# A change to a kernel

A Trainium2 kernel in raw Bass. Each change is traced through the code before it is run; then its result is given, and at the end why.

## The inputs

From the reference program:

~~~python
D_MODEL = 2048
BATCH = 1
SEQ = 512
DEPTH = 1
DEC_BATCH = 8
DEC_SEQ = 4
PAST_LEN = 4096
PAGE_SIZE = 128
HEAD_DIM = 128
N_META = 16
H_ATT = D_MODEL // 256
H_CONV = D_MODEL // 512
H_MLSTM = D_MODEL // 512
D_ATT = H_ATT * HEAD_DIM
D_CONV = H_CONV * HEAD_DIM
D_MLSTM = H_MLSTM * HEAD_DIM
D_MIX = D_ATT + D_CONV + D_MLSTM
CONV_WIDTH = 3
D_FF = 4 * D_MODEL
Q_BLOCK = 128
CHUNK = 128
D_IN = 3 * D_ATT + 3 * D_CONV + 4 * D_MLSTM + 2 * H_MLSTM
ALPHA = (2 * DEPTH) ** 0.25
BETA_INIT = (8 * DEPTH) ** -0.25
SB_SCALE = HEAD_DIM ** -0.5
SB_BIAS_INIT = -6.0
MLSTM_K_SCALE = HEAD_DIM ** -0.5
LN_EPS = 1e-5
RMS_EPS = 1e-6
kernel_name = 'hymba_sb_conv_mlstm_step'
_drawn_inputs = setup_inputs
def setup_inputs(seed: int = 0) -> dict:
    key = jax.random.key(seed)
    ks = jax.random.split(key, 23)
    f32 = jnp.float32
    n_pages = PAST_LEN // PAGE_SIZE
    n_phys = (DEC_BATCH * n_pages * 5) // 4
    def nrm(k, shape, scale=1.0):
        return jax.random.normal(k, shape, f32) * scale
    page_table = jax.random.permutation(ks[4], n_phys)[: DEC_BATCH * n_pages]
    page_table = page_table.reshape(DEC_BATCH, n_pages).astype(jnp.int32)
    return {
        'x_prompt': nrm(ks[0], (BATCH, SEQ, D_MODEL)),
        'x_sample': nrm(ks[1], (DEC_BATCH, DEC_SEQ, D_MODEL)),
        'cache_k': nrm(ks[2], (DEPTH, n_phys, PAGE_SIZE, H_ATT, HEAD_DIM)),
        'cache_v': nrm(ks[3], (DEPTH, n_phys, PAGE_SIZE, H_ATT, HEAD_DIM)),
        'page_table': page_table,
        'state_conv': nrm(ks[5], (DEPTH, DEC_BATCH, CONV_WIDTH - 1, D_CONV)),
        'state_C': nrm(ks[6], (DEPTH, DEC_BATCH, H_MLSTM, HEAD_DIM, HEAD_DIM), 0.1),
        'state_n': nrm(ks[7], (DEPTH, DEC_BATCH, H_MLSTM, HEAD_DIM), 0.1),
        'state_m': nrm(ks[8], (DEPTH, DEC_BATCH, H_MLSTM)),
        'meta_tokens': nrm(ks[9], (N_META, D_MODEL)),
        'w_in': nrm(ks[10], (DEPTH, D_MODEL, D_IN), D_MODEL ** -0.5),
        'sb_bias': SB_BIAS_INIT + nrm(ks[22], (DEPTH, H_ATT), 0.1),
        'conv_w': nrm(ks[11], (DEPTH, CONV_WIDTH, D_CONV), CONV_WIDTH ** -0.5),
        'b_i': nrm(ks[12], (DEPTH, H_MLSTM), 0.1),
        'b_f': 3.0 + nrm(ks[13], (DEPTH, H_MLSTM), 0.5),
        'g_mix': 1.0 + nrm(ks[14], (DEPTH, D_MIX), 0.05),
        'w_out': nrm(ks[15], (DEPTH, D_MIX, D_MODEL), BETA_INIT * D_MIX ** -0.5),
        'ln1_g': 1.0 + nrm(ks[16], (DEPTH, D_MODEL), 0.05),
        'ln1_b': nrm(ks[17], (DEPTH, D_MODEL), 0.02),
        'w_up': nrm(ks[18], (DEPTH, D_MODEL, D_FF), D_MODEL ** -0.5),
        'w_down': nrm(ks[19], (DEPTH, D_FF, D_MODEL), BETA_INIT * D_FF ** -0.5),
        'ln2_g': 1.0 + nrm(ks[20], (DEPTH, D_MODEL), 0.05),
        'ln2_b': nrm(ks[21], (DEPTH, D_MODEL), 0.02),
    }
def setup_inputs(seed=0):
    import zlib
    import numpy as np
    out = dict(_drawn_inputs(seed))
    spreads = {}
    factors = {'ln1_b': 2.687, 'ln2_b': 2.772}
    for name, (base, spread) in spreads.items():
        noise = np.random.default_rng([zlib.crc32(name.encode()), seed]).standard_normal(out[name].shape)
        drawn = base * np.exp(spread * noise) if base else spread * noise
        out[name] = __import__('jax').numpy.asarray(drawn.astype(out[name].dtype))
    for name, factor in factors.items():
        out[name] = (out[name] * factor).astype(out[name].dtype)
    return out
~~~

## The kernel

This version passes the check below. Parts that the changes do not touch are left out, as marked.

~~~python
from contextlib import ExitStack
import concourse.bass as bass
from concourse import mybir
F32 = mybir.dt.float32
F32R = mybir.dt.float32r
I32 = mybir.dt.int32
ALU = mybir.AluOpType
ACT = mybir.ActivationFunctionType
P = 128
D = 2048
KT = D // P
KH = KT // 2
NMETA, SEQ = 16, 512
TP = NMETA + SEQ
NB, NQ = 8, 4
NS = NB * NQ
T = TP + NS
HALF = T // 2
NTT = 5
TAIL = T - 4 * P
# ... lines 21 to 24 left out
HA, HC, HM = 8, 4, 4
HD = 128
NPAGE, PAGE = 32, 128
DFF = 4 * D
SCALE = HD ** -0.5
# ... lines 30 to 34 left out
U_MQ, U_MK, U_MV, U_MO = (3 * HA + 3 * HC + i * HM for i in range(4))
U_GATE = U_MO + HM
COL_GATE = U_GATE * HD
class Chain:
    def __init__(self, eng, sem, base=0):
        self.eng, self.sem, self.base, self.n = eng, sem, base, 0
    def __call__(self, ins):
        self.n += 1
        ins.then_inc(self.sem, 1)
        self.eng.wait_ge(self.sem, self.base + self.n)
# ... lines 45 to 58 left out
NSTEP = 8
# ... lines 60 to 102 left out
def phase_project(nc, dram, keep):
# ... lines 104 to 108 left out
    with ExitStack() as ctx:
        def sb(name, shape, dt=F32):
            return ctx.enter_context(nc.sbuf_tensor("prj_" + name, shape, dt))
        def sem(name):
            keep["prj_sems"].append(nc.alloc_semaphore("prj_" + name))
            return keep["prj_sems"][-1]
# ... lines 115 to 130 left out
        dec8, bias8 = cols[0:NB, 2 * NTT * HM:2 * NTT * HM + HM], cols[:, 2 * NTT * HM + HM:2 * NTT * HM + HM + HA]
# ... lines 132 to 146 left out
        S = ps("S", [P, 2, 512])
        O, X = ps("O", [P, 512]), ps("X", [P, 512])
        BANKS = [G[:, i, :] for i in range(4)] + [S[:, 0, :], S[:, 1, :], O[:, :], X[:, :]]
        x_in = [sem(f"x_in{i}") for i in range(NTT)]
        raw_full = [sem(f"raw_full{i}") for i in range(RAW)]
        stored = [sem(f"stored{i}") for i in range(STAGE)]
        k_in = [sem(f"k_in{i}") for i in range(2)]
        v_in = [sem(f"v_in{i}") for i in range(VR)]
        (x_ps, xh_done, xl_done, scratch_out, hi_done, lo_done, unit0_done, chunk_done, evac_done, consts, small_in, pages_in,
         table_in, kt_done, q_done, qk_done, p_done, dve, a_done, aT_ps, aT_done, av_done, o_copied, oT_ps,
         o_taken, gate_in, gate_dve, gate_act, gate_ps, gate_out, att_in) = (sem(x) for x in (
             "x_ps xh_done xl_done scratch_out hi_done lo_done unit0_done chunk_done evac_done consts small_in pages_in "
             "table_in kt_done q_done qk_done p_done dve a_done aT_ps aT_done av_done o_copied oT_ps "
             "o_taken gate_in gate_dve gate_act gate_ps gate_out att_in").split())
        v_in += [sem(f"v_last{i}") for i in range(EXTRA)]
# ... lines 162 to 184 left out
        def _(sp):
# ... lines 186 to 188 left out
            for t, (t0, r) in enumerate(TT):
# ... lines 190 to 192 left out
                elif t < 4:
# ... lines 194 to 197 left out
            def load_v(m):
                if value_before(m) is not None:
                    sp.wait_ge(av_done, value_before(m) + 1)
                elif m >= LAST:
# ... lines 202 to 217 left out
            def load_heads():
                sp.wait_ge(kt_done, NB * NSTEP)
                sp.dma_start(bias8, every_partition(dram["sb_bias"], HA)).then_inc(att_in, 16)
# ... lines 221 to 261 left out
        def _(po):
            G_ = nc.gpsimd
# ... lines 264 to 273 left out
            for quarter in range(4):
                ins = G_.iota(lane[32 * quarter:32 * (quarter + 1), :], pattern=[[0, NB * NSTEP]], base=0, channel_multiplier=1)
            ins.then_inc(consts, 1)
# ... lines 277 to 282 left out
            with nc.allow_non_contiguous_dma("128 words"):
                bias = dram["sb_bias"]
                for j in range(NJ):
                    for w in range(4):
                        for g in range(2):
                            row = 32 * j + 8 * w + NQ * g
                            po.dma_start(brow[row:row + NQ, :], bass.AP(bias.tensor, bias.offset + 2 * j + g, [[0, NQ], [1, 1]]))\
# ... lines 290 to 321 left out
        def _(pe):
# ... lines 323 to 365 left out
            def scores(k):
# ... lines 367 to 370 left out
                if s % 4 == 0 and b > 0:
                    pe.wait_ge(p_done, 2 * b - 1 + s // 4)
# ... lines 373 to 408 left out
            def turn_gates():
                pe.wait_ge(p_done, 2 * NB)
# ... lines 411 to 434 left out
        def _(ac):
# ... lines 436 to 443 left out
            for x in stage:
                A(x[:, 0:NMETA], ident[:, 0:NMETA], ACT.Copy, scale=0.0)
# ... lines 446 to 451 left out
            def evac(u):
# ... lines 453 to 464 left out
                if U_MO <= u < U_GATE:
                    ins = A(out, banks, ACT.Sigmoid)
                else:
                    ins = A(out, banks, ACT.Copy, scale=(SCALE if U_MK <= u < U_MV else 1.0))
                ins.then_inc(evac_done, 1)
# ... lines 470 to 473 left out
            def queries(b):
# ... lines 475 to 479 left out
                for quarter in range(4):
                    for db in range(4):
# ... lines 482 to 484 left out
                        ins = A(out, qs[32 * db:32 * (db + 1), :, NQ * b:NQ * (b + 1)].rearrange("p (j g) q -> p j g q", g=2), ACT.Copy)
                ins.then_inc(q_done, 1)
            def probabilities(b, half):
# ... lines 488 to 492 left out
                A(prob[:, 512 * half:512 * (half + 1)].rearrange("p (s i r) -> p s r i", s=4, r=NR),
                  S[:, half, :].rearrange("p (s r i) -> p s r i", s=4, r=NR), ACT.Sigmoid, bias=brow[:, 0:1], scale=SCALE).then_inc(p_done, 1)
# ... lines 495 to 505 left out
            for k in range(-QCHUNK, NSLOT):
# ... lines 507 to 532 left out
                if k == TAIL_SLOT + 3:
# ... lines 534 to 536 left out
                    A(x1, lf, ACT.Ln, bias=1.0).then_inc(gate_act, 1)
                if k == TAIL_SLOT + 4:
                    ac.wait_ge(gate_dve, 2)
                    A(drop, m_run, ACT.Exp, scale=-1.0)
# ... lines 541 to 544 left out
        def _(dv):
# ... lines 546 to 569 left out
            def kept(b, half):
                dv.wait_ge(p_done, 2 * b + half + 1)
                out = left[:, 1:513] if half else left[:, 513:1025]
                step(V.tensor_scalar(out, prob[:, 512 * half:512 * (half + 1)][:, ::-1], -1.0, 1.0, ALU.mult, ALU.add))
            def stick(b):
                kept(b, 1)
# ... lines 576 to 583 left out
            def take_output(b):
                dv.wait_ge(oT_ps, b + 1)
                for g in range(2):
                    src = X[:, g * HD:(g + 1) * HD].rearrange("p (j c) -> p j c", j=NJ)[:, :, NQ * g:NQ * (g + 1)]
                    ins = V.tensor_copy(o_dec[:, g:HA:2, NQ * b:NQ * (b + 1)], src)
                ins.then_inc(o_taken, 1)
# ... lines 590 to 599 left out
            def gates_scanned():
# ... lines 601 to 616 left out
                for q in range(NQ):
                    ins = V.tensor_tensor(f[:, q:NS:NQ], seg(fade, q), m0, ALU.add)
                ins.then_inc(gate_dve, 1)
# ... lines 620 to 625 left out
            for k in range(-QCHUNK, NSLOT):
# ... lines 627 to 636 left out
                if s == 5 and 0 <= b < NB:
                    kept(b, 0)
# ... lines 639 to 642 left out
                if k == TAIL_SLOT + 6:
                    gate_columns()
            take_output(NB - 1)
def phase_mix(nc, dram, keep, rest):
    ident, ones, o_dec, g_mix, hT = keep["ident"], keep["ones"], keep["o_dec"], keep["g_mix"], keep["hT"]
    w_raw, wh0, wl0 = rest["raw"], rest["wh0"], rest["wl0"]
    prj = dram["prj_scratch"]
    with ExitStack() as ctx:
        def sb(name, shape, dt=F32):
            return ctx.enter_context(nc.sbuf_tensor("mix_" + name, shape, dt))
        def sem(name):
            return ctx.enter_context(nc.semaphore("mix_" + name))
        def ps(name, shape):
            return ctx.enter_context(nc.psum_tensor("mix_" + name, shape, F32))
        att = [[sb(f"att{s}{j}", [P, T]) for j in range(3)] for s in range(2)]
        heads = keep["heads"] + [att[h % 2] for h in range(2, HA)]
        cnv = [[sb(f"cnv{s}{j}", [P, T]) for j in range(3)] for s in range(2)]
        mls = [[sb(f"mls{s}{j}", [P, T]) for j in range(4)] for s in range(2)]
        kvn = [sb(f"kvn{i}", [P, 2, NTT, HD]) for i in range(2)]
        shared = sb("shared", [P, 6 * T + 1 + 8 * P])
        prob = [shared[:, i * T:(i + 1) * T] for i in range(2)]
        left = shared[:, 3 * T:4 * T + 1]
        attn = [shared[:, (4 + i) * T + 1:(5 + i) * T + 1] for i in range(2)] + [shared[:, 2 * T:3 * T]]
        attnT = [shared[:, 6 * T + 1 + 4 * P * i:6 * T + 1 + 4 * P * (i + 1)].rearrange("p (k n) -> p k n", k=4) for i in range(2)]
        attnT4 = sb("attnT4", [P, NTT, TAIL])
        own = sb("own", [P, NS])
        not_prompt = keep["not_prompt"]
        unseen, unseen_tail = sb("unseen", [P, P], F32R), sb("unseen_tail", [TAIL, TAIL], F32R)
        mask_le, mask_tail_le = sb("mask_le", [P, P]), sb("mask_tail_le", [TAIL, TAIL])
        tn = sb("tn", [TAIL, HA])
        cols = sb("cols", [P, 2 * NTT * HM + HM + HA])
        b_col, e_col = (cols[:, i * NTT * HM:(i + 1) * NTT * HM].rearrange("p (t m) -> p t m", t=NTT) for i in range(2))
        dec8, bias8 = cols[0:NB, 2 * NTT * HM:2 * NTT * HM + HM], cols[:, 2 * NTT * HM + HM:2 * NTT * HM + HM + HA]
        gap_col, bias_not = sb("gap_col", [TAIL, 1]), sb("bias_not", [P, HA])
        bias_tail, bias_tail_not = sb("bias_tail", [TAIL, HA]), sb("bias_tail_not", [TAIL, HA])
        convw = sb("convw", [P, HC, 3])
        cnew = sb("cnew", [P, HC, 2 + 2 * NB])
        cout = sb("cout", [2 + 2 * NB, HC * HD])
        n0nat = sb("n0nat", [NB, HM, HD])
        n0T = sb("n0T", [P, HM, NB])
        csT = sb("csT", [P, HC, 2 * NB])
        cstate = sb("cstate", [2 * NB, HC * HD])
        sext = sb("sext", [P, NB * (2 + NQ)])
        uext, y = sb("uext", [P, T]), sb("y", [P, T])
        qsc = sb("qsc", [P, NB, TAIL])
        c0 = [sb(f"c0{i}", [P, NB, HD]) for i in range(2)]
        c0T = sb("c0T", [P, NB, HD + 1])
        m_row, sbc = sb("m_row", [P, HM, T]), sb("sbc", [P, HM, NS])
        wide = [TP, TP - P, TP - 2 * P, TP - 3 * P, TAIL]
        first = [sum(wide[0:k]) for k in range(NTT)]
        w_all = [shared[:, i * sum(wide):(i + 1) * sum(wide)] for i in range(2)]
        ws_all = shared[:, 2 * sum(wide):3 * sum(wide)]
        w = [[x[:, first[k]:first[k] + wide[k]] for k in range(NTT)] for x in w_all]
        ws = [ws_all[:, first[k]:first[k] + wide[k]] for k in range(NTT)]
        vn = [sb(f"vn{i}", [P, NTT, HD + 1]) for i in range(2)]
        kn = [kvn[i][:, 1, :, :] for i in range(2)]
        hn, vwp = kvn[0][:, 0, :, :], kvn[1][:, 0, :, :]
        vws = sb("vws", [TAIL, NB, HD])
        dens, inv = sb("dens", [P, NTT]), sb("inv", [P, NTT])
        cpr, npr, nsm = sb("cpr", [P, HD]), sb("npr", [1, HD]), sb("nsm", [NB, HD])
        sq = [x[:, 0:TM] for x in att[0] + att[1]] + [m_row[:, i, 0:TM] for i in range(HM)] + [x[:, 0:TM] for x in mls[0][2:4]]
        sd, rs = [mls[0][0][:, 0:HALF_M], keep["sd_late"]], mls[0][1][:, 0:HALF_M]
        pick = sb("pick", [P, 63])
        ident_r = sb("ident_r", [P, P], F32R)
        rs_hi, rs_lo = sb("rs_hi", [P, HALF_M], F32R), sb("rs_lo", [P, HALF_M], F32R)
        eps = sb("eps", [P, 1])
# ... lines 709 to 714 stand in the diff
        H4 = G[0][:, 1, 2 * (HD + 1):2 * (HD + 1) + TAIL]
        SCORE = [B4[:, 0:512], B6[:, 0:wide[1]], B4[:, 0:wide[2]], B5[:, 0:wide[3]], B5[:, 64:64 + TAIL]]
        att_in = [sem(f"att_in{i}") for i in range(2)]
        cnv_in = [sem(f"cnv_in{i}") for i in range(2)]
        c0_in = [sem(f"c0_in{i}") for i in range(2)]
        kv_out = [sem(f"kv_out{i}") for i in range(2)]
        mls_in = [sem(f"mls_in{i}") for i in range(2)]
        (small_in, state_in, consts, w_in, state_ps, state_taken, cols_taken, rows_in, kvT_done, kv_act, s_done, p_done, a_done,
         aT_ps, aT_done, o_ps, o_free, tail_done, dve, act, pool, cnew_ps, cout_done, conv_done,
         c0_ps, c0_copied, sml_ps, w_done, qsc_done, num_ps, den_done, hn_done, h_ps, h_done, vw_done,
         cp_ps, cs_ps, head_done, e_arg, e_done, m_out, sq_done, sq_ps, sd_done, rs_done, bc_ps,
         norm_done, w_hi0, unseen_done) = (sem(x) for x in (
             "small_in state_in consts w_in state_ps state_taken cols_taken rows_in kvT_done kv_act s_done p_done a_done "
             "aT_ps aT_done o_ps o_free tail_done dve act pool cnew_ps cout_done conv_done "
             "c0_ps c0_copied sml_ps w_done qsc_done num_ps den_done hn_done h_ps h_done vw_done "
             "cp_ps cs_ps head_done e_arg e_done m_out sq_done sq_ps sd_done rs_done bc_ps "
             "norm_done w_hi0 unseen_done").split())
        SPREAD = (G[1][:, 0, :], G[1][:, 1, :], B5, B6)
        SQ_ORDER = (*range(11), 12, 13, 14, 11, 15)
        GROUP_AT = [max(SQ_ORDER.index(h) for h in range(4 * i, 4 * i + 4)) + 1 for i in range(KT // 4)]
        nc.clear_and_free_semaphores(keep["prj_sems"])
        block = ctx.enter_context(nc.Block(no_gpsimd_drain=True))
        HALVES = [slice(0, HALF_M), slice(HALF_M, TM)]
        ORDER = (4, 3, 2, 1, 0)
        ML_ORDER = (0, 4, 1, 2, 3)
        ITEMS = NTT * HA
        @block.sync
        def _(sp):
            sp.dma_start(cstate[:, :], dram["state_conv"][0].rearrange("b j d -> (b j) d")).then_inc(state_in, 16)
            sp.dma_start(n0nat[:, :, :], dram["state_n"][0]).then_inc(state_in, 16)
            def load_att(h):
                if h >= 4:
                    sp.wait_ge(s_done, NTT * (h - 1))
                for j, u in enumerate((U_Q, U_K, U_V)):
                    sp.dma_start(att[h % 2][j][:, :], prj[u + h]).then_inc(att_in[h % 2], 16)
            def load_cnv(c):
                if c >= 2:
                    sp.wait_ge(conv_done, c - 1)
                for j, u in enumerate((U_BC, U_CC, U_XC)):
                    sp.dma_start(cnv[c % 2][j][:, :], prj[u + c]).then_inc(cnv_in[c % 2], 16)
            def load_mls(m):
                if m >= 2:
                    sp.wait_ge(num_ps, m - 1)
                    sp.wait_ge(h_done, m - 1)
                for j, u in enumerate((U_MQ, U_MK, U_MV, U_MO)):
                    sp.dma_start(mls[m % 2][j][:, :], prj[u + m]).then_inc(mls_in[m % 2], 16)
            def load_state(m):
                if m >= 2:
                    sp.wait_ge(m_out, 64 * (m - 1))
                sp.dma_start(c0[m % 2][:, :, :], dram["state_C"][0, :, m].rearrange("b v k -> v b k")).then_inc(c0_in[m % 2], 16)
            for h in range(2, 4):
                load_att(h)
            for m in range(2):
                load_mls(m)
                load_state(m)
            for c in range(2):
                load_cnv(c)
            rows = dram["gate_scratch"]
            for m in range(HM):
                sp.dma_start(m_row[:, m, :], every_partition(rows[m, 0:T], T)).then_inc(rows_in, 16)
                sp.dma_start(sbc[:, m, :], every_partition(rows[m, T:T + NS], NS)).then_inc(rows_in, 16)
            for u in range(2):
                sp.dma_start(w_raw[:, u, :, :], dram["w_out"][0][:, u * P:(u + 1) * P].rearrange("(k p) n -> p k n", p=P))\
                    .then_inc(w_in, 16)
            for h in range(4, HA):
                load_att(h)
            for n in range(2, HM):
                load_cnv(n)
                load_mls(n)
                load_state(n)
            sp.wait_ge(w_in, 32)
        @block.tensor
        def _(pe):
            mm, tr = nc.tensor.matmul, nc.tensor.transpose
            def turn_states():
                pe.wait_ge(state_in, 32)
                for c in range(HC):
                    tr(B7[:, 128 + c * 2 * NB:128 + (c + 1) * 2 * NB], cstate[:, c * P:(c + 1) * P], ident[0:2 * NB, 0:2 * NB])
                for m in range(HM):
                    last = tr(B7[:, 192 + m * NB:192 + (m + 1) * NB], n0nat[:, m, :], ident[0:NB, 0:NB])
                last.then_inc(state_ps, 1)
            def natural(v_T, k_T, v_bank, k_bank, tails):
                for t in range(4):
                    tr(v_bank[:, t * P:(t + 1) * P], v_T[:, t * P:(t + 1) * P], ident[:, :])
                for n, src in enumerate((v_T, k_T)):
                    tr(tails[0:TAIL, n * P:(n + 1) * P], src[:, 4 * P:T], ident[:, :])
                for t in range(4):
                    last = tr(k_bank[:, t * P:(t + 1) * P], k_T[:, t * P:(t + 1) * P], ident[:, :])
                last.then_inc(kvT_done, 1)
            def scores(i):
# ... lines 805 to 824 stand in the diff
                    last = mm(bank[:, w - P:w], ident_r[:, :], unseen[:, :], start=False, stop=True)
                last.then_inc(s_done, 1)
            def turn(i):
                h, n = divmod(i, NTT)
                t = ORDER[n]
                r = TT[t][1]
                pe.wait_ge(a_done, i + 1)
                if i >= 2:
                    pe.wait_ge(aT_done, i - 1)
                if n == 0:
                    pe.wait_ge(kv_act, h + 1)
                    mm(B6[:, 320:320 + NS], along_row(tn[0:TAIL, h:h + 1], P), ident[0:TAIL, NMETA:TAIL], start=True, stop=True)
                for k in range(t + 1):
                    kr = TT[k][1]
                    last = tr(AT[i % 2][0:kr, k * r:(k + 1) * r], attn[i % 3][0:r, k * P:k * P + kr], ident[0:r, 0:r])
                last.then_inc(aT_ps, 1)
            def weigh(i):
                h, n = divmod(i, NTT)
                t = ORDER[n]
                r = TT[t][1]
                pe.wait_ge(aT_done, i + 1)
                if n == 0:
                    pe.wait_ge(kv_act, h + 1)
                if n == 1 and h > 0:
                    pe.wait_ge(o_free, h)
                elif n == 1:
                    pe.wait_ge(state_taken, 1)
                out = B6[:, 256:256 + TAIL] if t == 4 else B7[:, t * P:(t + 1) * P]
                for k in range(t + 1):
                    kr = TT[k][1]
                    aT = attnT4[0:kr, k, :] if t == 4 else attnT[n % 2][0:kr, k, :]
                    last = mm(out, kvn[h % 2][0:kr, 0, k, :], aT, start=(k == 0), stop=(k == t))
                last.then_inc(o_ps, 1)
            for i in range(ITEMS + 3):
                h, n = divmod(i, NTT)
                if i < ITEMS:
                    scores(i)
                if i == 1:
                    turn_states()
                if 0 <= i - 2 < ITEMS:
                    turn(i - 2)
                if i < ITEMS and n == 0:
                    q_T, k_T, v_T = heads[h]
                    if h > 0:
                        pe.wait_ge(tail_done, h)
                    natural(v_T, k_T, KV[0], KV[1], B6)
                if i >= 3:
                    weigh(i - 3)
            pe.wait_ge(o_free, HA)
            pe.wait_ge(tail_done, HA)
            def begin(m):
                q_T, k_T, v_T, o_T = mls[m % 2]
                pe.wait_ge(mls_in[m % 2], 64 * (m // 2 + 1))
                if m > 0:
                    pe.wait_ge(c0_copied, m)
                natural(v_T, k_T, KV[0], KV[1], B6)
            def similar(m, k):
                q_T, k_T, v_T, o_T = mls[m % 2]
                k0, kr = TT[k]
                if k == 0:
                    mm(SCORE[0], k_T[:, 0:P], q_T[:, 0:512], start=True, stop=True)
                    return mm(B5[:, 0:NMETA], k_T[:, 0:P], q_T[:, 512:TP], start=True, stop=True)
                end = T if k == 4 else TP
                return mm(SCORE[k][0:kr, :], k_T[:, k0:k0 + kr], q_T[:, k0:end], start=True, stop=True)
            def turn_state(m):
                pe.wait_ge(c0_in[m % 2], 16 * (m // 2 + 1))
# ... lines 891 to 936 left out
                last.then_inc(cs_ps, 1)
            def pick_heads(i, c):
                pe.wait_ge(sq_done, GROUP_AT[i])
                for j in range(4):
                    last = mm(G[1][32 * j:32 * (j + 1), c, 0:HALF_M], pick[:, 31 - i:63 - i],
                              sq[(4 * i + j) % len(sq)][:, c * HALF_M:(c + 1) * HALF_M], start=(i == 0), stop=(i == KT // 4 - 1))
                if c == 1:
                    last.then_inc(sq_ps, 1)
            for m in range(HM):
                begin(m)
                similar(m, 0)
                similar(m, 4).then_inc(sml_ps, 1)
                if m > 0:
                    turn_head(m - 1)
                pe.wait_ge(kv_act, HA + m + 1)
                similar(m, 1).then_inc(sml_ps, 1)
                if m > 0:
                    update_prompt(m - 1)
                pe.wait_ge(w_done, NTT * m + 1)
                similar(m, 2).then_inc(sml_ps, 1)
                pe.wait_ge(w_done, NTT * m + 2)
                similar(m, 3).then_inc(sml_ps, 1)
                if m > 0:
                    update_samples(m - 1)
                turn_state(m)
                if m == HM - 1:
                    pe.wait_ge(consts, 5)
                    pe.wait_ge(c0_copied, HM)
                    for c in range(2):
                        pick_heads(0, c)
                gather(m)
            for i in (1, 2):
                for c in range(2):
                    pick_heads(i, c)
            turn_head(HM - 1)
            for c in range(2):
                pick_heads(KT // 4 - 1, c)
            update_prompt(HM - 1)
            for c in range(HC):
                last = tr(B4[0:2 + 2 * NB, c * P:(c + 1) * P], cnew[:, c, :], ident[:, :])
            last.then_inc(cnew_ps, 1)
            pe.wait_ge(sd_done, 2)
            pe.wait_ge(rs_done, 2)
            for h in range(KT):
                if h >= len(SPREAD):
                    pe.wait_ge(norm_done, h - len(SPREAD) + 1)
                out, row = SPREAD[h % len(SPREAD)][:, 0:HALF_M], root_row(h)
                mm(out, along_row(ident_r[:, row:row + 1], P), rs_hi[:, :], start=True, stop=False)
                mm(out, along_row(ident_r[:, row:row + 1], P), rs_lo[:, :], start=False, stop=True).then_inc(bc_ps, 1)
                if h == len(SPREAD) - 1:
                    update_samples(HM - 1)
        @block.scalar
        def _(ac):
            A = nc.scalar.activation
            step = Chain(ac, act)
            def sigmoid(i):
                h, n = divmod(i, NTT)
                t = ORDER[n]
                r = TT[t][1]
                w = T if t == 4 else (t + 1) * P
                ac.wait_ge(s_done, i + 1)
                if i >= 2:
                    ac.wait_ge(a_done, i - 1)
                if i >= 3:
                    ac.wait_ge(aT_ps, i - 2)
# ... lines 1002 to 1012 stand in the diff
                ins.then_inc(p_done, 1)
            def copy_aT(i):
                h, n = divmod(i, NTT)
                t = ORDER[n]
                r = TT[t][1]
                bank = AT[i % 2]
                ac.wait_ge(aT_ps, i + 1)
                if t == 4:
                    if h > 0:
                        ac.wait_ge(o_ps, NTT * (h - 1) + 1)
                    A(attnT4[:, 0:4, :], bank[:, 0:4 * r].rearrange("p (k r) -> p k r", k=4), ACT.Copy)
                    A(attnT4[0:r, 4, :], bank[0:r, 4 * r:5 * r], ACT.Copy).then_inc(aT_done, 1)
                else:
                    if i >= 3:
                        ac.wait_ge(o_ps, i - 1 if n >= 3 else i - 2)
                    A(attnT[n % 2][:, 0:t + 1, :], bank[:, 0:(t + 1) * P].rearrange("p (k r) -> p k r", k=t + 1),
                      ACT.Copy).then_inc(aT_done, 1)
            A(ident_r[:, :], ident[:, :], ACT.Copy)
            A(unseen_tail[:, :], keep["mask_tail"], ACT.Copy)
            A(unseen[:, :], keep["mask_lt"], ACT.Copy).then_inc(unseen_done, 1)
            ac.wait_ge(cols_taken, 1)
            for i in range(ITEMS + 3):
                h, n = divmod(i, NTT)
                if i < ITEMS:
                    sigmoid(i)
                if 0 <= i - 2 < ITEMS:
                    copy_aT(i - 2)
                if i < ITEMS and n == 0:
                    ac.wait_ge(kvT_done, h + 1)
                    if h >= 2:
                        ac.wait_ge(kv_out[h % 2], 96 * (h // 2))
                        ac.wait_ge(o_ps, NTT * (h - 1))
                    out = kvn[h % 2]
                    A(out[:, 1, 0:4, :], KV[1][:, :].rearrange("p (t d) -> p t d", t=4), ACT.Copy)
                    A(out[:, 0, 0:4, :], KV[0][:, :].rearrange("p (t d) -> p t d", t=4), ACT.Copy)
                    A(out[0:TAIL, :, 4, :], B6[0:TAIL, 0:2 * HD].rearrange("p (n d) -> p n d", n=2), ACT.Copy).then_inc(kv_act, 1)
                if n == 3 and h > 0:
                    ac.wait_ge(o_ps, NTT * h)
                    A(hT[:, h - 1, 0:512], B7[:, :], ACT.Copy).then_inc(o_free, 1)
            ac.wait_ge(o_ps, NTT * HA)
            A(hT[:, HA - 1, 0:512], B7[:, :], ACT.Copy).then_inc(o_free, 1)
            def square(h):
                if h >= len(sq):
                    ac.wait_ge(sq_ps, 1)
                A(sq[h % len(sq)], hT[:, h, NMETA:T], ACT.Square).then_inc(sq_done, 1)
            def exponentials(m, places):
                for n in places:
                    k = ML_ORDER[n]
                    x = w[m % 2][k][0:TT[k][1], :]
                    ac.wait_ge(e_arg, NTT * m + n + 1)
                    A(x, x, ACT.Exp).then_inc(e_done, 1)
            for m in range(HM):
                v, k_nat, wm = vn[m % 2], kn[m % 2], w[m % 2]
                ac.wait_ge(kvT_done, HA + m + 1)
                if m >= 2:
                    ac.wait_ge(cs_ps, m - 1)
                else:
                    ac.wait_ge(kv_out[m], 96 * HA // 2)
                A(v[:, 0:4, 0:HD], KV[0][:, :].rearrange("p (t d) -> p t d", t=4), ACT.Copy)
                A(v[0:TAIL, 4, 0:HD], B6[0:TAIL, 0:HD], ACT.Copy)
                A(k_nat[:, 0:4, :], KV[1][:, :].rearrange("p (t d) -> p t d", t=4), ACT.Copy)
                A(k_nat[0:TAIL, 4, :], B6[0:TAIL, HD:2 * HD], ACT.Copy).then_inc(kv_act, 1)
                exponentials(m, range(NTT) if m == 0 else range(2, NTT))
                if m == 0:
                    ac.wait_ge(tail_done, HA)
# ... lines 1078 to 1080 left out
                if m == 2:
                    ac.wait_ge(w_in, 32)
                    A(wh0[:, :, :], w_raw[:, 0, :, :], ACT.Copy).then_inc(w_hi0, 1)
# ... lines 1084 to 1092 left out
                for n in range(2):
                    ins = A(c0T[:, 4 * n:4 * n + 4, 0:HD], KV[n].rearrange("p (b v) -> p b v", b=4), ACT.Copy)
                ins.then_inc(c0_copied, 1)
# ... lines 1096 to 1102 left out
                for k in range(NTT):
                    kr = NMETA if k == 4 else P
                    last_col = TP - 1 - TT[k][0]
                    A(vwp[0:kr, k, :], v[0:kr, k, 0:HD], ACT.Copy, scale=wm[k][0:kr, last_col:last_col + 1])
                for b in range(NB):
                    col = NMETA + NQ * b + NQ - 1
                    ins = A(vws[:, b, :], v[0:TAIL, 4, 0:HD], ACT.Copy, scale=wm[4][0:TAIL, col:col + 1])
                ins.then_inc(vw_done, 1)
# ... lines 1111 to 1122 left out
                for t, (t0, r) in enumerate(TT):
                    ins = A(hn[0:r, t, :], N[t][0:r, 0:HD], ACT.Copy, scale=inv[0:r, t:t + 1])
                ins.then_inc(hn_done, 1)
# ... lines 1126 to 1128 left out
            for c in range(2):
                A(sd[c], G[1][:, c, 0:HALF_M], ACT.Sqrt, scale=1.0 / HD, bias=eps[:, 0:1]).then_inc(sd_done, 1)
# ... lines 1131 to 1135 left out
        def _(dv):
# ... lines 1137 to 1139 left out
            V.tensor_scalar(bias_not[:, :], bias8, -1.0, None, ALU.mult)
            step(V.tensor_copy(gap_col[:, :], not_prompt))
            step(V.tensor_scalar(bias_tail[:, :], bias8[0:TAIL, :], gap_col[:, :], None, ALU.add))
# ... lines 1143 to 1148 left out
            def stick(i):
# ... lines 1150 to 1154 left out
                dv.wait_ge(p_done, i + 1)
# ... lines 1156 to 1162 left out
            for i in range(ITEMS + 4):
# ... lines 1164 to 1170 left out
                if n == 3 and h < HA:
                    dv.wait_ge(o_ps, NTT * h + 1)
                    step(V.tensor_tensor(own[:, :], o_dec[:, h, :], B6[:, 320:320 + NS], ALU.mult))
                    V.tensor_copy(hT[:, h, 512:TP], B6[:, 256:256 + NMETA])
                    V.tensor_tensor(hT[:, h, TP:T], own[:, :], B6[:, 256 + NMETA:256 + TAIL], ALU.add).then_inc(tail_done, 1)
# ... lines 1176 to 1203 left out
            def weights(m, n):
# ... lines 1205 to 1213 left out
                if k == 0:
                    V.tensor_tensor(out[:, 0:512], wk[:, 0:512], SCORE[0], ALU.mult)
                    ins = V.tensor_tensor(out[:, 512:TP], wk[:, 512:TP], B5[:, 0:NMETA], ALU.mult)
                else:
                    ins = V.tensor_tensor(out[0:kr, :], wk[0:kr, :], SCORE[k][0:kr, :], ALU.mult)
                ins.then_inc(w_done, 1)
            def old_state(m):
                q_T = mls[m % 2][0]
# ... lines 1222 to 1224 left out
                V.tensor_tensor(diag, q_T[:, TP:T].rearrange("p (b q) -> p b q", b=NB),
# ... lines 1226 to 1249 left out
            def update_samples(m):
                dv.wait_ge(cs_ps, m + 1)
                state = c0[m % 2]
                for b in range(NB):
                    last = NQ * b + NQ - 1
                    ins = V.scalar_tensor_tensor(state[:, b, :], state[:, b, :], sbc[:, m, last:last + 1],
                                                 G[0][:, b // 4, b % 4 * P:(b % 4 + 1) * P], ALU.mult, ALU.add)
                ins.then_inc(head_done, 1)
# ... lines 1258 to 1280 left out
            dv.wait_ge(w_hi0, 1)
# ... lines 1282 to 1289 left out
            for h in range(KT):
                x = hT[:, h, NMETA:NMETA + HALF_M]
                dv.wait_ge(bc_ps, h + 1)
                V.scalar_tensor_tensor(x, x, g_mix[:, h:h + 1], SPREAD[h % len(SPREAD)][:, 0:HALF_M], ALU.mult, ALU.mult)\
                    .then_inc(norm_done, 1)
# ... lines 1295 to 1297 left out
        def _(po):
            G_ = nc.gpsimd
# ... lines 1300 to 1346 left out
def twice(bank):
    return bass.AP(bank.tensor, bank.offset, [bank.ap[0], [0, 2], bank.ap[1]])
# ... lines 1349 to 1359 left out
def phase_out(nc, dram, keep, big):
# ... lines 1361 to 1363 left out
    with ExitStack() as ctx:
# ... lines 1365 to 1372 left out
        def sem(name):
            return ctx.enter_context(nc.semaphore("out_" + name))
# ... lines 1375 to 1380 left out
        ident_r = sb("ident_r", [P, P], F32R)
# ... lines 1382 to 1386 left out
        raw_full = [sem(f"raw_full{i}") for i in range(2)]
        xr_in = [sem(f"xr_in{i}") for i in range(2)]
        (hi_done, lo_done, unit_done, y_done, consts, small_in,
         hh_done, hl_done, total_done, shift_done, c_done, c2_done, c2_ps, sd1_done,
         x1_done, acc_done, stat_done, sub_done, mul_done, bc_ps, norm_done, dve) = (sem(x) for x in (
             "hi_done lo_done unit_done y_done consts small_in "
             "hh_done hl_done total_done shift_done c_done c2_done c2_ps sd1_done "
             "x1_done acc_done stat_done sub_done mul_done bc_ps norm_done dve").split())
# ... lines 1395 to 1426 left out
        def _(po):
            G_ = nc.gpsimd
            G_.memset(eps[:, 1:2], LN_EPS).then_inc(consts, 1)
            for c, cols in enumerate(HALVES):
                for n in range(KT - 1):
# ... lines 1432 to 1434 left out
                    if n == 0:
                        ins = G_.tensor_copy(total[:, cols], y[:, 0, cols])
                    else:
                        po.wait_ge(total_done, (KT - 1) * c + n)
                        ins = G_.tensor_tensor(total[:, cols], total[:, cols], y[:, n, cols], ALU.add)
                    ins.then_inc(total_done, 1)
        @block.tensor
        def _(pe):
# ... lines 1443 to 1455 left out
            def over_features(bank, rows, c, start, stop):
                return mm(bank[:, c, 0:HALF_M], ones[:, :], rows[:, HALVES[c]], start=start, stop=stop)
            def spread(h):
                if h >= len(SPREAD):
                    pe.wait_ge(norm_done, h - len(SPREAD) + 1)
                row = along_row(ident_r[:, root_row(h):root_row(h) + 1], P)
                mm(SPREAD[h % len(SPREAD)], row, root_hi[:, :], start=True, stop=False)
                mm(SPREAD[h % len(SPREAD)], row, root_lo[:, :], start=False, stop=True).then_inc(bc_ps, 1)
            def early_mean(c):
                if c == 0:
                    pe.wait_ge(norm_done, KT)
# ... lines 1467 to 1514 left out
        def _(ac):
# ... lines 1516 to 1522 left out
            def split(n):
                for i in range(2):
                    split_part(n, i)
# ... lines 1526 to 1531 left out
            def mean_of(c, times):
                A((centre if times == EARLY * P else shift)[:, HALVES[c]], R[:, c, 0:HALF_M], ACT.Copy, scale=-1.0 / times)\
                    .then_inc(shift_done, 1)
            def deviation(c):
                ac.wait_ge(stat_done, 4 * c + 5)
                A(rs[:, HALVES[c]], rs[:, HALVES[c]], ACT.Sqrt, bias=eps[:, 1:2]).then_inc(sd1_done, 1)
            def scale(k, c):
                x = y[:, k, HALVES[c]]
                ac.wait_ge(mul_done, KT * c + k + 1)
                A(x, x, ACT.Identity, scale=vecs[:, 0, k:k + 1], bias=vecs[:, 1, k:k + 1]).then_inc(x1_done, 1)
# ... lines 1542 to 1546 left out
            split(1)
            A(ident_r[:, :], ident[:, :], ACT.Copy)
# ... lines 1549 to 1551 left out
            for j in range(NPASS - 1):
                split(j + 2)
                c, u = divmod(j, KT)
                for h in second_half(j):
                    ac.wait_ge(norm_done, h + 1)
# ... lines 1557 to 1570 left out
                if LN0_AT <= j < LN0_AT + KH:
                    for k in range(2 * (j - LN0_AT), 2 * (j - LN0_AT) + 2):
                        scale(k, 0)
# ... lines 1574 to 1579 left out
            for k in range(KT):
                scale(k, 1)
# ... lines 1582 to 1585 left out
        def _(dv):
# ... lines 1587 to 1592 left out
            def split(n):
                for i in range(2):
                    split_part(n, i)
# ... lines 1596 to 1643 left out
            split(1)
            V.reciprocal(rs[:, HALVES[1]], sd_late).then_inc(stat_done, 1)
            for j in range(NPASS - 1):
# ... lines 1647 to 1659 left out
                split(j + 2)
                for h in second_half(j):
                    x = hT[:, h, HALVES[1]]
                    dv.wait_ge(bc_ps, h + 1)
                    V.scalar_tensor_tensor(x, x, g_mix[:, h:h + 1], SPREAD[h % len(SPREAD)], ALU.mult, ALU.mult).then_inc(norm_done, 1)
# ... lines 1665 to 1704 left out
def phase_ff(nc, dram, keep, big):
# ... lines 1706 to 1716 left out
    W = HALF_M
    Q = [raw[i // 2][:, KH * (i % 2):KH * (i % 2) + KH, :] for i in range(4)]
    all_raw = keep["raw"][:, :, :, :].rearrange("p a k n -> p (a k n)")
    with ExitStack() as ctx:
        def sem(name):
            return ctx.enter_context(nc.semaphore("ff_" + name))
# ... lines 1723 to 1743 left out
        COMBOS = 7
        PLACE = (6, 3, 4, 2, 0, 1, 5)
        made = [base[:, KT * T - 4 * W:KT * T + 4 * W], over("made1", [P, 8 * W], U_AT)[:, :]]
        split = [[base[:, (2 * i + j) * COMBOS * W:(2 * i + j + 1) * COMBOS * W] for j in range(2)] for i in range(2)]
# ... lines 1748 to 1761 left out
        X = [[G[2 * i + d // 2][:, d % 2, :] for d in range(DOWN)] for i in range(2)]
        SAMPLE = MEAN = X[1][3]
        QUARTERS = [slice(WIDE * d, WIDE * (d + 1)) for d in range(DOWN)]
        DVE_AT = {x: n + 1 for n, x in enumerate(
            ("moments s", "square s", "moments 0", "centre 0", "scale s", "gain s", "out s", "out 0", "moments 1", "centre 1",
# ... lines 1767 to 1772 left out
        raw_full = [sem(f"raw_full{i}") for i in range(4)]
        five_full = [sem(f"five_full{i}") for i in range(7)]
        spilled = [sem(f"spilled{i}") for i in range(2)]
        win_in = [sem(f"win_in{i}") for i in range(COMBOS)]
        y_in = [sem(f"y_in{i}") for i in range(2)]
        (hi_done, lo_done, up_done, sum_done, copied, added, relu_done, positive, uh_done, low_done, down_ps, y_done, turned,
         sums_made, combo_hi, combo_lo, y_out, small_in, sample_ps, end_act, end_dve, end_pool, dve, stored) = (
            sem(x) for x in ("hi_done lo_done up_done sum_done copied added relu_done positive uh_done low_done down_ps y_done turned "
                             "sums_made combo_hi combo_lo y_out small_in sample_ps end_act end_dve end_pool dve stored".split()))
# ... lines 1782 to 1838 left out
        def _(sp):
# ... lines 1840 to 1860 left out
            def spill(b):
# ... lines 1862 to 1864 left out
                for j in range(2):
                    sp.dma_start(dram["u_scratch"][chunk, j, :, :, k, :].rearrange("c p t -> p c t"),
                                 split[i][j].rearrange("p (c t) -> p c t", c=COMBOS)).then_inc(spilled[i], 16)
# ... lines 1868 to 1922 left out
            for v in range(NVISIT - 1):
# ... lines 1924 to 1941 left out
                elif more and 3 <= p < 6:
# ... lines 1943 to 1982 left out
        def _(pe):
# ... lines 1984 to 2015 left out
            def seven(g):
                banks, wide = banks_of(g), g < NUP
                v = g - NUP
                for n, (role, x) in enumerate(PRODUCTS):
                    pe.wait_ge(lo_done, base_of(g) + n + 1)
                    if n == 0:
                        if g == 0:
                            pe.wait_ge(copied, 4)
                        elif g == 1:
                            pe.wait_ge(y_done, FIRST_ADDS)
                        elif g < NUP + 2:
# ... lines 2027 to 2030 left out
                    elif wide and n in (3, 5, 6):
                        pe.wait_ge(copied, 4 + 4 * g + {3: 1, 5: 3, 6: 4}[n])
                    elif n in (3, 5, 6):
# ... lines 2034 to 2063 left out
            def down_last(base):
# ... lines 2065 to 2067 left out
                for t in range(NT):
                    if t >= 2:
                        pe.wait_ge(end_dve, DVE_AT[f"centre {t - 2}"])
                    for d in range(DOWN):
                        if t == 0:
                            pe.wait_ge(lo_done, base + d + 1)
                        if t == 1 and d == 3:
                            pe.wait_ge(end_dve, DVE_AT["scale s"])
                        w_hi, w_lo = (flat(x).rearrange("p (k n) -> p k n", k=FB) for x in slots[d])
                        bank = X[t % 2][d]
                        for k in range(FB):
                            mm(bank, uh_end[:, 1 - k, tokens(t)], w_hi[:, k, :], start=(k == 0), stop=False)
                            mm(bank, ul_end[:, 1 - k, tokens(t)], w_hi[:, k, :], start=False, stop=False)
                            mm(bank, uh_end[:, 1 - k, tokens(t)], w_lo[:, k, :], start=False, stop=False)
                        for j in range(4):
                            last = mm(bank[:, j * P:(j + 1) * P], y[:, 4 * d + j, tokens(t)], ident_a, start=False, stop=(j == 3))
# ... lines 2084 to 2098 left out
        def _(ac):
            A = nc.scalar.activation
            def high(n, src, wide=True):
                if n >= FIRST + RING:
                    ac.wait_ge(up_done, n - FIRST - RING + DOWN + 1)
                elif n >= DOWN + RING:
                    ac.wait_ge(down_ps, 4 * (n - DOWN - RING + 1))
                elif n >= RING:
# ... lines 2107 to 2143 left out
            def copy(out, bank, g, n):
                ac.wait_ge(up_done, product_at(g, n))
                A(out, bank, ACT.Copy).then_inc(copied, 1)
# ... lines 2147 to 2158 left out
            def combos_high(b):
# ... lines 2160 to 2165 left out
                A(split[i][0].bitcast(F32R), combos(b), ACT.Copy).then_inc(combo_hi, 1)
# ... lines 2167 to 2201 left out
            A(ident_a, ident[:, :], ACT.Copy, scale=ALPHA).then_inc(end_act, 1)
            ac.wait_ge(end_pool, POOL_AT["part_sum"])
            some = part_sum[:, 64:96]
            A(select.rearrange("p (a n) -> p a n", a=4), bass.AP(some.tensor, some.offset, [some.ap[0], [0, 4], some.ap[1]]),
              ACT.Copy, scale=0.25).then_inc(end_act, 1)
            ac.wait_ge(sample_ps, PE_AT["rows"])
            A(rows, SAMPLE, ACT.Copy).then_inc(end_act, 1)
            def deviation(t):
                ac.wait_ge(end_dve, DVE_AT[f"moments {t}"])
                s = 4 * (t % 2)
                A(mv[:, s + 2:s + 3], mv[:, s + 1:s + 2], ACT.Sqrt, bias=eps).then_inc(end_act, 1)
            ac.wait_ge(sample_ps, PE_AT["var"])
            A(mv_s[:, 4:5], MEAN[:, 1:2], ACT.Sqrt, bias=eps).then_inc(end_act, 1)
            deviation(0)
            ac.wait_ge(end_dve, DVE_AT["scale s"])
            A(out_s, rows, ACT.Identity, scale=mv_s[:, 4:5], bias=mv_s[:, 5:6]).then_inc(end_act, 1)
# ... lines 2218 to 2220 left out
        def _(dv):
# ... lines 2222 to 2319 left out
            for g in range(NUP):
# ... lines 2321 to 2336 left out
                V.tensor_tensor(split[half_of(b - 1)][1].bitcast(F32R), combos(b - 1), split[half_of(b - 1)][0], ALU.subtract).then_inc(combo_lo, 1)
# ... lines 2338 to 2392 left out
            def statistics(t, banks):
                for d in banks:
                    dv.wait_ge(down_ps, KT + DOWN * t + d + 1)
                    ins = V.bn_stats(stats[:, d, :], X[t % 2][d])
                return ins
# ... lines 2398 to 2400 left out
            def centre(t):
                s = 4 * (t % 2)
                dv.wait_ge(end_dve, DVE_AT[f"moments {t}"])
                for i in range(2):
                    last = V.scalar_tensor_tensor(
# ... lines 2406 to 2455 left out
        def _(po):
            G_ = nc.gpsimd
            def made_sum(out, in0, in1, op):
                G_.tensor_tensor(out, in0, in1, op).then_inc(sums_made, 1)
            for b in range(1, NUP + 1):
# ... lines 2461 to 2463 left out
                elif b > 2:
# ... lines 2465 to 2550 left out
~~~

## The check

Each version is built for the chip and then run in the instruction-level simulator with its race detector on. The run must end, and the outputs must be finite and agree with the reference within bounds. A version can fail by a data race, a semaphore race, a deadlock, NaN or inf, wrong values, a read of memory that it has not written, or a refusal by the build. The simulator fills memory that was never written with NaN and refuses most reads of bytes that still belong to an earlier tile.

## Change 1, to the kernel above

~~~diff
--- before.py
+++ after.py
@@ -709,6 +709,7 @@
         G = [ps(f"G{i}", [P, 2, 512]) for i in range(2)]
         B4, B5, B6, B7 = (ps(f"B{i}", [P, 512]) for i in range(4, 8))
         S45 = [B4, B5]
+        S_TAIL = B6[0:TAIL, 512 - TAIL:512]
         AT = [G[0][:, i, :] for i in range(2)]
         KV = [G[1][:, i, :] for i in range(2)]
         N = [G[0][:, t // 3, t % 3 * (HD + 1):(t % 3 + 1) * (HD + 1)] for t in range(NTT)]
@@ -805,20 +806,19 @@
                 h, n = divmod(i, NTT)
                 t = ORDER[n]
                 q_T, k_T, v_T = heads[h]
+                bank = S45[i % 2]
+                if i >= 2:
+                    pe.wait_ge(p_done, i - 1)
                 if n == 0:
                     if h >= 2:
                         pe.wait_ge(att_in[h % 2], 48 * (h // 2))
-                    if i > 0:
-                        pe.wait_ge(p_done, i)
-                    mm(S45[0][0:TAIL, 0:4 * P], q_T[:, 4 * P:T], k_T[:, 0:4 * P], start=True, stop=True)
-                    mm(S45[1][0:TAIL, 0:TAIL], q_T[:, 4 * P:T], k_T[:, 4 * P:T], start=True, stop=False)
+                    mm(bank[0:TAIL, 0:4 * P], q_T[:, 4 * P:T], k_T[:, 0:4 * P], start=True, stop=True)
+                    mm(S_TAIL, q_T[:, 4 * P:T], k_T[:, 4 * P:T], start=True, stop=False)
                     if i == 0:
                         pe.wait_ge(unseen_done, 1)
-                    last = mm(S45[1][0:TAIL, 0:TAIL], ident_r[0:TAIL, 0:TAIL], unseen_tail[:, :], start=False, stop=True)
+                    last = mm(S_TAIL, ident_r[0:TAIL, 0:TAIL], unseen_tail[:, :], start=False, stop=True)
                 else:
-                    pe.wait_ge(p_done, i if n < 3 else i - 1)
                     w = (t + 1) * P
-                    bank = S45[(t + 1) % 2]
                     if t > 0:
                         mm(bank[:, 0:w - P], q_T[:, t * P:w], k_T[:, 0:w - P], start=True, stop=True)
                     mm(bank[:, w - P:w], q_T[:, t * P:w], k_T[:, w - P:w], start=True, stop=False)
@@ -1002,11 +1002,11 @@
                 seen, kept = prob[i % 2][0:r, :], attn[i % 3][0:r, :]
                 if t == 4:
                     bias, bias_off = bias_tail[:, h:h + 1], bias_tail_not[:, h:h + 1]
-                    A(seen[:, 4 * P:T], S45[1][0:r, 0:TAIL], ACT.Sigmoid, bias=bias8[0:r, h:h + 1], scale=SCALE)
-                    A(seen[:, 0:4 * P], S45[0][0:r, 0:4 * P], ACT.Sigmoid, bias=bias, scale=SCALE)
-                    ins = A(kept[:, 0:4 * P], S45[0][0:r, 0:4 * P], ACT.Sigmoid, bias=bias_off, scale=-SCALE)
+                    A(seen[:, 4 * P:T], S_TAIL, ACT.Sigmoid, bias=bias8[0:r, h:h + 1], scale=SCALE)
+                    A(seen[:, 0:4 * P], S45[i % 2][0:r, 0:4 * P], ACT.Sigmoid, bias=bias, scale=SCALE)
+                    ins = A(kept[:, 0:4 * P], S45[i % 2][0:r, 0:4 * P], ACT.Sigmoid, bias=bias_off, scale=-SCALE)
                 else:
-                    bank = S45[(t + 1) % 2]
+                    bank = S45[i % 2]
                     ins = A(seen[:, 0:w], bank[0:r, 0:w], ACT.Sigmoid, bias=bias8[0:r, h:h + 1], scale=SCALE)
                     if w > P:
                         ins = A(kept[:, 0:w - P], bank[0:r, 0:w - P], ACT.Sigmoid, bias=bias_not[0:r, h:h + 1], scale=-SCALE)
~~~

### Trace

**Step 1. The hunks.**
- Hunk 1: new name `S_TAIL = B6[0:TAIL, 512 - TAIL:512]`. T = 528 + 32 = 560, TAIL = 48, so partitions 0:48, columns 464:512 of bank B6.
- Hunk 2, `scores` on TensorE: the score bank becomes `S45[i % 2]` for every item. The waits `p_done >= i` (n = 0, 1, 2) and `p_done >= i - 1` (n = 3, 4) become one `p_done >= i - 1` for i >= 2. The tail block moves from B5 to `S_TAIL`.
- Hunk 3, `sigmoid` on ScalarE: the same banks are read, `S45[i % 2]` and `S_TAIL`.

**Step 2. Operands and first reads.** `S_TAIL` is fp32 PSUM starting at partition 0, byte offset 464 × 4 = 1856, 192 bytes wide, ending at 2048: one bank. TensorE writes it in `scores(5h)`, ScalarE reads it after `ac.wait_ge(s_done, i + 1)`, and `s_done` is raised by the last matmul into `S_TAIL`. Writer and reader both use `S45[i % 2]`. No space is added.

**Step 3. Reuse of B4 and B5.** Is `p_done >= i - 1` enough? `sigmoid(j)` raises `p_done` to j + 1 on its last activation.
- i = 0 writes B4, i = 1 writes B5, with no earlier reader in this phase.
- i = 2 writes B4, last read by `sigmoid(0)`: it needs 1 and waits for 1.
- i = 5 (head 1, n = 0) writes B5, last read by `sigmoid(3)`: needs 4, waits 4.
- i = 39 writes B5, last read by `sigmoid(37)`: needs 38, waits 38.

While `sigmoid(i)` reads one bank, `scores(i + 1)` writes the other. `pe.wait_ge(p_done, i - 1)` closes this.

**Step 4. Bytes of B6.** Its other users in the attention loop are `natural` (tails, columns 0:256), `weigh` at t = 4 (256:304) and the `tn` matmul in `turn` (320:352). `S_TAIL` at 464:512 overlaps none. The previous read of `S_TAIL`, `sigmoid(5(h-1))`, raises `p_done` to 5h − 4, and `scores(5h)` waits for 5h − 1, so byte reuse is ordered. The pair `start=True, stop=False` then `start=False, stop=True` is adjacent on TensorE, so no other matmul clears the written-bits between them. The group of `weigh` is also contiguous and begins with `start=(k == 0)`.

**Step 5. The bank rule.** Disjoint columns are not sufficient. The Trainium skill, "PSUM — Partial Sum Buffer", states that two different engines in one bank and quadrant collide even at different columns, and that guarding must go by bank and quadrant. `S_TAIL` covers quadrants 0 and 1. The accesses to B6 for head h, with i = 5h:
- TensorE: `scores(5h)` and `natural` at loop trip 5h, the `tn` matmul at trip 5h + 2, `weigh(5h)` at trip 5h + 3.
- ScalarE: `sigmoid(5h)`, then the copy of `B6[0:TAIL, 0:2 * HD]` raising `kv_act`.
- VectorE: the tail step at trip 5h + 3, reading 320:352 and 256:304, raising `tail_done`.

**Step 6. `natural` against `sigmoid`, head 0.** TensorE at i = 0 runs `scores(0)`, which raises `s_done` to 1. `turn(-2)` is skipped, and `if h > 0` skips the `tail_done` wait. `natural(v_T, k_T, KV[0], KV[1], B6)` follows with no wait in its body: four transposes into `KV[0]`, then `tr(tails[0:TAIL, n * P:(n + 1) * P], src[:, 4 * P:T], ident[:, :])` into B6, partitions 0:48.

ScalarE's `sigmoid(0)` waits for `s_done >= 1` and first runs `A(seen[:, 4 * P:T], S_TAIL, ...)`, a read of B6, partitions 0:48. Is either side ordered after the other? ScalarE waits for `kvT_done >= 1` only after `sigmoid(0)` in its loop. Its earlier waits cannot depend on `natural`: `cols_taken` is not raised by TensorE in the printed lines, and TensorE's first `p_done` wait comes at `scores(2)`. Both sides are released by the same increment of `s_done`. The TensorE write and the ScalarE read share bank B6 and quadrants 0 and 1, unordered. Before the change that read went to B5, which `natural` never touches.

**Step 7. Middle and last heads.** At i = 15 (h = 3): `scores(15)` waits `p_done >= 14`; `turn(13)` waits `a_done >= 14` and `aT_done >= 12`; then `tail_done >= 3`; then `natural`. On ScalarE `copy_aT(11)` raises `aT_done` to 12 at trip 13, before `sigmoid(15)`. `a_done >= 14` follows `p_done >= 14`, from `sigmoid(13)`. `tail_done >= 3` follows `o_ps >= 11`. None implies `p_done >= 16`. At i = 35 (h = 7) the values are 34, 34, 32 and 7, short of 36 in the same way. The unordered pair of step 6 recurs for all eight heads.

**Step 8. `scores(5h)` against the VectorE tail of head h − 1.** `pe.wait_ge(tail_done, h)` stands after `scores(i)`, so it does not guard the new write. For h = 1, `scores(5)` waits `p_done >= 4`, and `turn(2)` earlier waited `a_done >= 3`. The tail step sits at VectorE trip 3. Where `stick` stands in that loop is in lines left out, so whether the tail step precedes `stick(2)` cannot be read. `sigmoid(3)` waits only `a_done >= 2`. The printed lines give no edge from `tail_done` to this write; it stays a second, later suspicion.

**Step 9. Other B6 pairs.** The `tn` matmul waits `pe.wait_ge(kv_act, h + 1)`, raised by the ScalarE copy queued after `sigmoid(5h)`. The Trainium skill, "TensorE: Matmul & The Clock Gate", gives the ScalarE queue as strict FIFO, and the copy itself waits on `kvT_done`; this pair is covered by `kv_act`. `weigh(5h)` has the same wait. The ScalarE tail copy of head h − 1 precedes `scores(5h)` through that same `kv_act >= h`, taken at trip 5h − 3.

**Step 10. Weakened waits and deadlock.** The removed waits were `p_done >= i` at n = 0, 1, 2. They protected B4 and B5, now covered by step 3. The reload of `att` is guarded by `s_done >= NTT * (h - 1)`, unchanged. The count of increments on `s_done` and `p_done` stays 40 each, each from one engine. Lower wait values cannot create a cycle. The later use `SCORE[1] = B6[:, 0:wide[1]]` follows `pe.wait_ge(o_free, HA)`, raised on ScalarE after all sigmoids.

**Step 11. Weighing.** Bytes, written-bits, shapes and semaphore counts are consistent, so no wrong value, unwritten read or deadlock follows from them. The fault met first is step 6: at i = 0, the tail transposes of `natural` write B6 while `sigmoid(0)` may read `S_TAIL` in the same bank and quadrants, with no semaphore edge on any schedule. Step 8 is possible and later. The accesses are at disjoint columns, so the result depends on the check counting bank conflicts, which it lists among data races. The forecast is a failure by a PSUM bank conflict on B6.

Verdict before the run: it fails with a data race (chance of passing: 14 in 100).

### Result

The version failed with a data race.

~~~text
PsumBankConflict: PSUM bank conflict (core 0): Activation READ(mix_B6) and the earlier PE WRITE(mix_B6) both use PSUM bank 6, partitions 0-31, and nothing orders them: the earlier instruction is PE instruction #8340 and engine Activation is only synchronized with PE instructions through #8334.
Prior Instruction I-14879 :  PE Matmult out=[dt.float32@mix_B6_set+128:[[512, 48], [1, 128]]] in=[dt.float32@ident_set:[[128, 128], [1, 128]], dt.float32@base_set+5168:[[10048, 128], [1, 48]]] start_tensor_calc=True stop_tensor_calc=True is_transpose=True tile_size=(128, 64) tile_position=(0, 0) 
Current Instruction I-15948 : ACT Activation wait:S[mix_s_done]>=1 out=[dt.float32@mix_shared_set+512:[[4385, 48], [1, 48]]] in=[dt.float32@mix_B6_set+464:[[512, 48], [1, 48]], dt.float32@mix_cols_set+44:[[52, 48], [1, 1]], 0.08838834764831845, 0] func=ActivationFunctionType.Sigmoid 
~~~

## Trying a fix

Step 6 found this fault: the message's PE transpose at `mix_B6` offset 128 is the key tail of `natural`, and the Activation at offset 464, waiting `s_done>=1`, is `sigmoid(0)` reading `S_TAIL`. Step 8's unguarded write is mended by moving `tail_done` ahead of `scores(i)`.

~~~diff
--- before.py
+++ after.py
@@ -859,4 +859,6 @@
                 h, n = divmod(i, NTT)
                 if i < ITEMS:
+                    if n == 0 and h > 0:
+                        pe.wait_ge(tail_done, h)
                     scores(i)
                 if i == 1:
@@ -866,6 +868,5 @@
                 if i < ITEMS and n == 0:
                     q_T, k_T, v_T = heads[h]
-                    if h > 0:
-                        pe.wait_ge(tail_done, h)
+                    pe.wait_ge(p_done, i + 1)
                     natural(v_T, k_T, KV[0], KV[1], B6)
                 if i >= 3:
~~~

`p_done >= i + 1` puts `natural` after `sigmoid(i)`, whose printed TensorE inputs are already issued. The earlier `tail_done >= h` orders the VectorE reads before both the new write and the new ScalarE read of B6. The tail step needs `weigh(5h - 5)`, issued at trip 5h − 2, so a cycle is unlikely. The remaining risk is a VectorE wait in left-out lines, or another conflict hidden behind the first. Chance of passing: 87 in 100.

The patched version passed the check.

The pass confirms that the moved `tail_done` wait and the added `p_done` wait together leave no reported conflict on B6; neither was tested alone, and the patched version was not run on a chip. `p_done >= i + 1` cures the fault with more order than needed: it awaits all three activations of `sigmoid(i)` and holds the `KV[0]` transposes too. At n = 1 `scores` is again behind the previous `sigmoid`, an overlap given up. Step 8 remains a suspicion and not a found fault: whether its write was unguarded depends on left-out lines, so the try was too sure in calling it so.

## Why change 1 failed

The deciding rule is in the Trainium skill, "PSUM — Partial Sum Buffer": two engines must be ordered per bank and quadrant, not per address. In the original kernel the transposes of `natural` needed no wait on `sigmoid`, because the tail scores were read from B5.

By that page a chip is harmed whenever the two accesses overlap in time: `PSUM_COLLISION`, status 1004, and mostly wrong data for the reader (not run).

The trace in hindsight. Steps 5 and 6 decided it and named the reported pair at head 0.

Step 6, "Both sides are released by the same increment of `s_done`", is false: TensorE does not wait on `s_done`; `natural` follows in program order.

Step 8, "`sigmoid(3)` waits only `a_done >= 2`", is false: it also waits `s_done >= 4` and `aT_ps >= 1`.

Step 11, "which it lists among data races", is false: the description of the check names a data race but does not mention bank conflicts. Only the result shows that it counts them.

Left-out lines underlay step 6 (who raises `cols_taken`), step 7 (where `a_done` is raised) and step 8. The message settles step 6: ScalarE is synchronized only through #8334. The failing run reached neither heads 1 to 7 nor step 8's suspicion. The patched version puts `tail_done >= h` before `scores(5h)`, which orders that suspected pair; its pass does not show whether the pair was unordered before.

To carry over. When a change moves a matmul output into free columns of a PSUM bank already in use, list every access to that bank and quadrant, and pair each new write and each new read with the accesses of the other engines. Find an order for each pair, by one semaphore or a chain of them with program order, including for TensorE writes issued right after the increment that releases the reader.
